# A change to a kernel

A Trainium2 kernel in raw Bass. Each change is traced through the code before it is run; then its result is given, and at the end why.

## The inputs

From the reference program:

~~~python
D_MODEL = 1024
BATCH = 1
SEQ = 1024
DEPTH = 1
CONV_WIDTH = 3
D_CONV = D_MODEL
CONV_GROUPS = 16
RET_HEADS = 4
RET_QK_DIM = D_MODEL // RET_HEADS
RET_V_DIM = 2 * D_MODEL // RET_HEADS
D_RET_QK = RET_HEADS * RET_QK_DIM
D_RET_V = RET_HEADS * RET_V_DIM
CHUNK = 128
ROPE_BASE = 10000.0
EPS = 1e-6
SPLITS = (D_CONV, D_CONV, D_CONV, D_CONV, D_RET_QK, D_RET_QK, D_RET_V, D_RET_V, D_MODEL, D_MODEL)
D_IN = sum(SPLITS)
kernel_name = "hybrid_shortconv_retention_gated_merge"
_drawn_inputs = setup_inputs
def setup_inputs(seed: int = 0) -> dict:
    key = jax.random.key(seed)
    ks = jax.random.split(key, 10)
    f32 = jnp.float32
    x = jax.random.normal(ks[0], (BATCH, SEQ, D_MODEL), f32)
    norm_g = 1.0 + 0.01 * jax.random.normal(ks[1], (DEPTH, D_MODEL), f32)
    w_in = jax.random.normal(ks[2], (DEPTH, D_MODEL, D_IN), f32) * D_MODEL ** -0.5
    conv_w = jax.random.normal(ks[3], (DEPTH, CONV_WIDTH, D_CONV), f32) * CONV_WIDTH ** -0.5
    conv_b = 0.01 * jax.random.normal(ks[4], (DEPTH, D_CONV), f32)
    w_a_out = jax.random.normal(ks[5], (DEPTH, D_CONV, D_MODEL), f32) * D_CONV ** -0.5
    w_b_out = jax.random.normal(ks[6], (DEPTH, D_RET_V, D_MODEL), f32) * D_RET_V ** -0.5
    w_o = jax.random.normal(ks[7], (DEPTH, D_MODEL, D_MODEL), f32) * D_MODEL ** -0.5
    final_g = 1.0 + 0.01 * jax.random.normal(ks[8], (D_MODEL,), f32)
    return {"x": x, "norm_g": norm_g, "w_in": w_in, "conv_w": conv_w, "conv_b": conv_b,
            "w_a_out": w_a_out, "w_b_out": w_b_out, "w_o": w_o, "final_g": final_g}
def setup_inputs(seed=0):
    import zlib
    import numpy as np
    out = dict(_drawn_inputs(seed))
    spreads = {}
    factors = {'norm_g': 6.154, 'conv_b': 200.0, 'final_g': 200.0, 'w_b_out': 8.0}
    for name, (base, spread) in spreads.items():
        noise = np.random.default_rng([zlib.crc32(name.encode()), seed]).standard_normal(out[name].shape)
        drawn = base * np.exp(spread * noise) if base else spread * noise
        out[name] = __import__('jax').numpy.asarray(drawn.astype(out[name].dtype))
    for name, factor in factors.items():
        out[name] = (out[name] * factor).astype(out[name].dtype)
    return out
~~~

## The kernel

This version passes the check below. Parts that the changes do not touch are left out, as marked.

~~~python
from contextlib import ExitStack
import numpy as np
import concourse.bass as bass
from concourse import mybir
F32 = mybir.dt.float32
F32R = mybir.dt.float32r
BF16 = mybir.dt.bfloat16
ACT = mybir.ActivationFunctionType
ALU = mybir.AluOpType
P = 128
D = 1024
T = 1024
KT = D // P
TT = T // P
BANK = 512
BANKS = 8
BLOCK = 1024
HEADS = 4
QK = D // HEADS
DQ = QK // P
V = 2 * D // HEADS
ET = V // P
CHUNK = P
EPS = 1e-6
HALF = T // 2
# ... lines 26 to 55 stand in the diff
    freq = (10000.0 ** (-(np.arange(0, QK, 2, dtype=np.float32) / np.float32(QK)).astype(np.float64)))
# ... lines 57 to 69 left out
    return rope, table.astype(np.float32), np.eye(P, dtype=np.float32)
# ... lines 71 to 77 stand in the diff
        return stack.enter_context(nc.sbuf_tensor(name, shape, dt))
    def sem(name):
        return held.enter_context(nc.semaphore(name))
    w_hi = sb(held, "w_hi", [P, RING, BLOCK], F32R)
    w_lo = sb(held, "w_lo", [P, RING, BLOCK], F32R)
    w_raw = sb(held, "w_raw", [P, RAW, BLOCK], F32)
    ident = sb(held, "ident", [P, P], F32)
# ... lines 85 to 88 left out
    rms_var, rms_scale, minus_half = (small[:, n * TT:(n + 1) * TT] for n in range(3))
    square_sum = small[:, 3 * TT:4 * TT]
    eps = small[:, 4 * TT:4 * TT + 1]
# ... lines 92 to 109 stand in the diff
            with ExitStack() as s2:
                u_pad = sb(s2, "u_pad", [P, T + CONV - 1], F32)
# ... lines 112 to 116 left out
        with ExitStack() as s:
# ... lines 118 to 123 left out
            state_hi = sb(s, "state_hi", [P, 2, DQ * V], F32R)
            state_lo = sb(s, "state_lo", [P, 2, DQ * V], F32R)
# ... lines 126 to 129 left out
            with ExitStack() as s2:
                rope_sb = sb(s2, "rope_sb", [P, 2, T], F32)
                turn_1 = sb(s2, "turn_1", [P, T], F32)
# ... lines 133 to 153 stand in the diff
        table[:, 0:P], table[:, P:P + 1], table[:, P + 1:P + 2], table[:, P + 2:P + 3], table[:, P + 3:P + 4])
    raw_in = [sem(f"raw_in{n}") for n in range(RAW)]
    hi_ready = sem("hi_ready")
    parts_ready = sem("parts_ready")
    block_done = sem("block_done")
# ... lines 159 to 178 stand in the diff
    mixed_out = sem("mixed_out")
    rope_in = sem("rope_in")
    turn_step = sem("turn_step")
# ... lines 182 to 188 stand in the diff
    state_ready = sem("state_ready")
    o_square_ready = sem("o_square_ready")
    o_var_ready = sem("o_var_ready")
# ... lines 192 to 197 stand in the diff
    merged_ready = sem("merged_ready")
# ... lines 199 to 202 left out
    last_square_ready = sem("last_square_ready")
# ... lines 204 to 209 stand in the diff
    def pair(j):
        return psum[:, 2 * j:2 * j + 2, :].rearrange("p b n -> p (b n)")
    block = held.enter_context(nc.Block())
    @block.sync
    def _(sp):
        def load_block(b, offset):
# ... lines 216 to 246 stand in the diff
        with sp.Fori(0, KT // 2) as i:
# ... lines 248 to 251 left out
                    sp.dma_start(mixed_a_d[2 * i + j // 2], mixed_a[:, j // 2, :]).then_inc(mixed_out, 16)
# ... lines 253 to 282 stand in the diff
# ... lines 283 to 290 left out
            with sp.Fori(0, YB_BLOCKS // RING - 1) as i:
                for j in range(RING):
# ... lines 293 to 302 stand in the diff
                if first + YB_BLOCKS + k + RAW + 2 < STREAM:
                    load_block(0, first + YB_BLOCKS + k)
# ... lines 305 to 326 stand in the diff
            pool.wait_ge(o_square_ready, TT * h + (n + 1))
# ... lines 328 to 330 left out
# ... lines 331 to 354 stand in the diff
            n = offset
# ... lines 356 to 387 stand in the diff
            act.wait_ge(conv_step, CONV_STEPS * c + 3)
            nc.scalar.activation(u_pad[:, CONV - 1:], pair(0), ACT.Copy).then_inc(pair_read[0], 1)
            split_hi(4 * c, CONV_0 + 3)
            split_hi(4 * c, CONV_0 + 4)
            act.wait_ge(block_done, 4 * c + (RING + CONV_0 + 3))
            act.wait_ge(conv_step, CONV_STEPS * c + 4)
            nc.scalar.activation(gate_zb[:, :], pair(2), ACT.Sigmoid).then_inc(sig_c_ready, 1)
# ... lines 395 to 421 left out
        with act.Fori(0, HEADS) as h:
            for j in range(4):
                split_hi(HEAD_BLOCKS * h, HEAD_0 + j + 2)
                if j % 2:
                    for d, part in enumerate((turn_1, turn_2)):
                        dst = (q_hi, k_hi)[j // 2]
                        act.wait_ge(turn_step, 2 * TURN_STEPS * h + (TURN_STEPS * (1 + j // 2) + (3, 5)[d]))
                        nc.scalar.activation(dst[:, d, :], part[:, :], ACT.Copy).then_inc(turn_hi_ready, 1)
            for s in range(4):
                split_hi(HEAD_BLOCKS * h, HEAD_0 + 4 + s + 2)
            for t in range(TT):
# ... lines 433 to 460 stand in the diff
            nc.scalar.activation(o_hi[:, e % RING, :], o_raw[:, e % RING, :], ACT.Copy).then_inc(o_hi_ready, 1)
        split_o_hi(0, 0)
        split_o_hi(0, 1)
        for half in range(2):
# ... lines 465 to 474 left out
            for k in range(KT):
                act.wait_ge(merged_ready, half * KT + k + 1)
                if half and k == 0:
                    act.wait_ge(block_done, RING + LAST_0 + HALF_BLOCKS)
# ... lines 479 to 486 stand in the diff
                    act.wait_ge(last_square_ready, half * OUT_TILES + t)
                nc.scalar.activation(unused_last[:, :], result[:, t, :], ACT.Square,
                                     accum_out=square_sum[:, t % 2:t % 2 + 1]).then_inc(last_square_ready, 1)
    @block.vector
    def _(dve):
        def split_lo(b, offset):
            n = offset
# ... lines 494 to 530 stand in the diff
# ... lines 531 to 535 left out
            dve.wait_ge(pair_read[0], c + (READ_CONV + 1))
            dve.wait_ge(block_done, 4 * c + (RING + CONV_0 + 2))
# ... lines 538 to 598 left out
        def score(h, n):
# ... lines 600 to 609 left out
            nc.vector.tensor_tensor(score_lo[:, n % 2, :], at[:, 0:P], score_hi[:, n % 2, :].bitcast(F32),
                                    ALU.subtract).then_inc(pair_read[0], 1)
        def new_state(h, n):
            for b in (2, 3):
                dve.wait_ge(bank_full[b], full_head(b, h, 1 + n))
            if n == 0:
                made = nc.vector.tensor_copy(state[:, :], pair(1))
            else:
# ... lines 618 to 631 stand in the diff
# ... lines 632 to 640 left out
# ... lines 641 to 666 stand in the diff
                split_lo(0, first + j + 2)
            dve.wait_ge(gates_back, 32 * (half + 1))
            n0 = half * KT
            def gated(k):
                if k < BANKS - 1:
                    dve.wait_ge(bank_full[k], full_last(k, half, 0))
# ... lines 673 to 691 left out
            for k in range(1, KT):
                add_mixed(k)
                if first + YB_BLOCKS + k + 1 < STREAM:
                    split_lo(0, first + YB_BLOCKS + k + 1)
# ... lines 696 to 701 stand in the diff
            dve.wait_ge(final_in, 16)
            def add_x(t):
                dve.wait_ge(bank_full[2 * t], full_last(2 * t, half, 1))
                if t < OUT_TILES - 1:
                    dve.wait_ge(bank_full[2 * t + 1], full_last(2 * t + 1, half, 1))
# ... lines 707 to 720 left out
    def _(pe):
        def product(dst, left, right, start, stop, l=slice(None), r=slice(None)):
            (l_hi, l_lo), (r_hi, r_lo) = left, right
# ... lines 724 to 736 stand in the diff
                    last = product(psum[:, 2 * j + part, :], (w_hi[:, slot, w], w_lo[:, slot, w]),
                                   (hi[:, k, t], lo[:, k, t]), k == 0, k == KT - 1)
            last.then_inc(block_done, 1)
        def row_blocks(b, n, read):
            for s in range(4):
                pe.wait_ge(parts_ready, b + (n + s + 1))
                slot = (n + s) % RING
                for kk in range(2):
                    k = 2 * s + kk
                    for t in range(TT):
                        if k == 0 and t % 2 == 0:
                            pe.wait_ge(pair_read[t // 2], read(t // 2))
                        rows, c = slice(t * P, (t + 1) * P), slice(kk * V, (kk + 1) * V)
                        last = product(psum[:, t, :], (h_hi[:, k, rows], h_lo[:, k, rows]),
                                       (w_hi[:, slot, c], w_lo[:, slot, c]), k == 0, k == KT - 1)
                        if k == KT - 1 and t < BANKS - 1:
# ... lines 753 to 781 stand in the diff
            return slice(n * P, (n + 1) * P)
        def scores(h, n):
            bank = n % 2
            pe.wait_ge(pair_read[0], head_read(0, h, 3 + max(n - 1, 0)))
# ... lines 786 to 801 left out
        def rows(h, n):
# ... lines 803 to 807 left out
            if n:
                pe.wait_ge(state_ready, (TT - 1) * h + n)
                for d in range(DQ):
                    c = slice(d * V, (d + 1) * V)
                    last = product(psum[:, bank, :], (q_hi[:, d, chunk(n)], q_lo[:, d, chunk(n)]),
                                   (state_hi[:, (n - 1) % 2, c], state_lo[:, (n - 1) % 2, c]), False, d == DQ - 1)
# ... lines 814 to 820 stand in the diff
            last.then_inc(bank_full[bank], 1)
        pe.wait_ge(ident_ready, 1)
        with pe.Fori(0, HEADS) as h:
            for j in range(4):
                channel_block(HEAD_BLOCKS * h, HEAD_0 + j, j, head_read(j, h, 0), h_hi, h_lo)
            row_blocks(HEAD_BLOCKS * h, HEAD_0 + 4, lambda j: head_read(j, h, 1))
# ... lines 827 to 832 stand in the diff
            for n in range(TT):
# ... lines 834 to 836 left out
                if n + 1 < TT - 1:
# ... lines 838 to 844 stand in the diff
            pe.wait_ge(o_ready, 4 * i + (half * YB_BLOCKS + e + 1))
# ... lines 846 to 855 left out
        for half in range(2):
# ... lines 857 to 880 left out
def weight_stream(w_in, w_a, w_b, w_o):
    def channels(w, c0):
        return w[:, c0:c0 + P].reshape(KT, P, P).transpose(1, 0, 2).reshape(P, BLOCK)
    def columns(w, c0):
        return [w[2 * s * P:(2 * s + 2) * P, c0:c0 + V].reshape(2, P, V).transpose(1, 0, 2).reshape(P, BLOCK)
                for s in range(4)]
# ... lines 887 to 894 stand in the diff
        blocks += [channels(w_in, ga0 + d * P), channels(w_a, d * P)]
# ... lines 896 to 901 stand in the diff
# ... lines 902 to 904 left out
    rope, table, identity = constants()
# ... lines 906 to 909 left out
        "columns": np.ascontiguousarray(np.concatenate([a.reshape(KT, P).T for a in per_tile], axis=1)),
# ... lines 911 to 923 left out
~~~

## The check

Each version is built for the chip and then run in the instruction-level simulator with its race detector on. The run must end, and the outputs must be finite and agree with the reference within bounds. A version can fail by a data race, a semaphore race, a deadlock, NaN or inf, wrong values, a read of memory that it has not written, or a refusal by the build. The simulator fills memory that was never written with NaN and refuses most reads of bytes that still belong to an earlier tile.

## Change 1, to the kernel above

~~~diff
--- before.py
+++ after.py
@@ -26,30 +26,34 @@
 CONV = 3
 RING = 4
 RAW = 2
-GB_BLOCKS, SILU_BLOCKS, CONV_BLOCKS, MIX_BLOCKS = KT, 4 * HEADS, 4 * KT, 2 * KT
-HEAD_BLOCKS, YB_BLOCKS, OUT_BLOCKS = 8, HEADS * ET, KT
-SILU_0 = GB_BLOCKS
-CONV_0 = SILU_0 + SILU_BLOCKS
+X_RING = 4
+GB_BLOCKS, CONV_BLOCKS, MIX_BLOCKS = KT, 4 * KT, 2 * KT
+HEAD_BLOCKS, YB_BLOCKS, OUT_BLOCKS = 8 + ET, HEADS * ET, KT
+SILU_0 = 8
+CONV_0 = GB_BLOCKS
 MIX_0 = CONV_0 + CONV_BLOCKS
 HEAD_0 = MIX_0 + MIX_BLOCKS
 LAST_0 = HEAD_0 + HEADS * HEAD_BLOCKS
 HALF_BLOCKS = YB_BLOCKS + OUT_BLOCKS
 STREAM = LAST_0 + 2 * HALF_BLOCKS
 READ_GB = 1
-READ_SILU = READ_GB + GB_BLOCKS // 4
-READ_CONV = READ_SILU + 2 * HEADS
+READ_CONV = READ_GB + GB_BLOCKS // 4
 READ_MIX = READ_CONV + KT
 READ_HEAD = READ_MIX + MIX_BLOCKS // 4
 RET_READS = [TT, TT - 1, TT, TT]
+HEAD_READS = [n + 4 for n in RET_READS]
+SILU_PAIR = [3, 0, 1, 2]
 def head_read(j, h, n):
-    return (3 + RET_READS[j]) * h + (READ_HEAD + n)
+    return HEAD_READS[j] * h + (READ_HEAD + n)
 def ret_read(j, h, n):
-    return head_read(j, h, 3 + n + 1)
+    return head_read(j, h, (4 if j == 3 else 3) + n + 1)
+def silu_reads(m):
+    return 4 if m == 0 else HEAD_READS[SILU_PAIR[m]]
 def last_read(j, half, n):
-    return READ_HEAD + HEADS * (3 + RET_READS[j]) + 3 * half + n
+    return READ_HEAD + HEADS * HEAD_READS[j] + 3 * half + n
 def full_head(bank, h, n):
     uses = [4, 4, TT - 1, TT - 1, 4, 4, 4, 4][bank]
-    return uses * h + n if bank == 7 else (1 + uses) * h + (HEADS + n + 1)
+    return uses * h + n if bank == 7 else (1 + uses) * h + (n + 1)
 def full_last(bank, half, n):
     return full_head(bank, HEADS, 0) + 2 * half + n
 def constants():
@@ -71,7 +75,7 @@
 def build(nc, x_t, x_rows, columns, weights, final_g, rope, head_table, identity, out):
     gate_b_d = nc.dram_tensor("gate_b_scratch", (KT, P, T), F32, kind="Internal").ap()
     mixed_a_d = nc.dram_tensor("mixed_a_scratch", (KT, P, T), F32, kind="Internal").ap()
-    silu_d = nc.dram_tensor("silu_scratch", (HEADS, TT, P, V), F32, kind="Internal").ap()
+    silu_d = nc.dram_tensor("silu_scratch", (HEADS * ET, P, T), F32, kind="Internal").ap()
     o_d = nc.dram_tensor("o_scratch", (2, HEADS * ET, P, HALF), F32, kind="Internal").ap()
     held = ExitStack()
     def sb(stack, name, shape, dt):
@@ -92,18 +96,19 @@
     psum = held.enter_context(nc.psum_tensor("psum", [P, BANKS, BANK], F32))
     def g_col(k):
         return cols[:, k:k + 1]
+    with ExitStack() as s:
+        rows_raw = sb(s, "rows_raw", [P, TT, D], F32)
+        diagonal = sb(s, "diagonal", [P, TT, P], F32)
+        ones = sb(s, "ones", [P, P], F32)
     with ExitStack() as upper:
         h_hi = sb(upper, "h_hi", [P, KT, T], F32R)
         h_lo = sb(upper, "h_lo", [P, KT, T], F32R)
         with ExitStack() as s:
-            x_raw = sb(s, "x_raw", [P, KT, T], F32)
-            squares = sb(s, "squares", [P, KT, T], F32)
-            ones = sb(s, "ones", [P, P], F32)
-            diagonal = sb(s, "diagonal", [P, TT, P], F32)
-        with ExitStack() as s:
+            xg_hi = sb(s, "xg_hi", [P, KT, T], F32R)
+            xg_lo = sb(s, "xg_lo", [P, KT, T], F32R)
+            x_raw = sb(s, "x_raw", [P, X_RING, T], F32)
             gate_b = sb(s, "gate_b", [P, 4, T], F32)
-            sig_z = sb(s, "sig_z", [P, TT, V], F32)
-            silu_z = sb(s, "silu_z", [P, TT, V], F32)
+            factors = sb(s, "factors", [P, T], F32)
         with ExitStack() as s:
             y_hi = sb(s, "y_hi", [P, KT, T], F32R)
             y_lo = sb(s, "y_lo", [P, KT, T], F32R)
@@ -133,21 +138,22 @@
                 turn_2 = sb(s2, "turn_2", [P, T], F32)
             with ExitStack() as s2:
                 state = sb(s2, "state", [P, DQ * V], F32)
-                silu_in = sb(s2, "silu_in", [P, 2, V], F32)
                 o_t = sb(s2, "o_t", [P, 2, ET, P], F32)
                 o_rows = sb(s2, "o_rows", [P, V], F32)
                 table = sb(s2, "table", [P, P + 4], F32)
                 unused = sb(s2, "unused", [P, V], BF16)
+                silu_z = sb(s2, "silu_z", [P, T], F32)
     with ExitStack() as last:
-        o_raw = sb(last, "o_raw", [P, RING, HALF], F32)
-        o_hi = sb(last, "o_hi", [P, RING, HALF], F32R)
-        o_lo = sb(last, "o_lo", [P, RING, HALF], F32R)
         m_hi = sb(last, "m_hi", [P, KT, HALF], F32R)
         m_lo = sb(last, "m_lo", [P, KT, HALF], F32R)
         merged = sb(last, "merged", [P, KT, HALF], F32)
+        result = sb(last, "result", [P, 4, D], F32)
+        o_raw = sb(last, "o_raw", [P, RING, HALF], F32)
+        silu_raw = sb(last, "silu_raw", [P, RING, HALF], F32)
+        o_hi = sb(last, "o_hi", [P, RING, HALF], F32R)
+        o_lo = sb(last, "o_lo", [P, RING, HALF], F32R)
         gate_b_in = sb(last, "gate_b_in", [P, KT, HALF], F32)
         mixed_in = sb(last, "mixed_in", [P, KT, HALF], F32)
-        result = sb(last, "result", [P, 4, D], F32)
         final_sb = sb(last, "final_sb", [P, D], F32)
         unused_last = sb(last, "unused_last", [P, D], BF16)
     decay, key_decay, xi_mean, xi, chunk_decay = (
@@ -159,20 +165,23 @@
     bank_full = [sem(f"bank_full{b}") for b in range(BANKS)]
     pair_read = [sem(f"pair_read{j}") for j in range(BANKS // 2)]
     consts_in = sem("consts_in")
-    x_in = [sem(f"x_in{k}") for k in range(KT)]
+    ident_in = sem("ident_in")
+    x_in = [sem(f"x_in{n}") for n in range(X_RING)]
+    rows_in = [sem(f"rows_in{t}") for t in range(TT)]
     pool_consts = sem("pool_consts")
     ident_ready = sem("ident_ready")
+    xg_hi_ready = sem("xg_hi_ready")
+    xg_ready = sem("xg_ready")
     squares_ready = sem("squares_ready")
-    sums_full = sem("sums_full")
+    var_ready = sem("var_ready")
     rms_ready = sem("rms_ready")
     diag_ready = sem("diag_ready")
-    rms_full = sem("rms_full")
+    factors_full = sem("factors_full")
     h_scaled = sem("h_scaled")
     h_hi_ready = sem("h_hi_ready")
-    h_ready = sem("h_ready")
+    h_ready = [sem(f"h_ready{n}") for n in range(2)]
+    gate_b_ready = sem("gate_b_ready")
     gate_b_out = sem("gate_b_out")
-    sig_z_ready = sem("sig_z_ready")
-    silu_out = sem("silu_out")
     sig_c_ready = sem("sig_c_ready")
     conv_step = sem("conv_step")
     y_ready = sem("y_ready")
@@ -182,7 +191,8 @@
     turn_hi_ready = sem("turn_hi_ready")
     v_hi_ready = sem("v_hi_ready")
     table_in = sem("table_in")
-    silu_back = [sem(f"silu_back{n}") for n in range(2)]
+    sig_z_ready = sem("sig_z_ready")
+    silu_out = sem("silu_out")
     score_made = sem("score_made")
     score_hi_ready = sem("score_hi_ready")
     state_hi_ready = sem("state_hi_ready")
@@ -192,6 +202,9 @@
     o_scale_ready = sem("o_scale_ready")
     o_out = [sem(f"o_out{n}") for n in range(2)]
     o_back = [sem(f"o_back{n}") for n in range(RING)]
+    first_back = sem("first_back")
+    silu_back = [sem(f"silu_back{n}") for n in range(RING)]
+    o_gated = sem("o_gated")
     o_hi_ready = sem("o_hi_ready")
     o_ready = sem("o_ready")
     gates_back = sem("gates_back")
@@ -204,6 +217,7 @@
     last_var_ready = sem("last_var_ready")
     last_scale_ready = sem("last_scale_ready")
     result_ready = sem("result_ready")
+    first_out = sem("first_out")
     result_out = sem("result_out")
     CONV_STEPS, TURN_STEPS = 5, 6
     OUT_TILES = HALF // P
@@ -216,31 +230,45 @@
             n = offset + RAW + 2
             sp.wait_ge(parts_ready, b + (n - RAW + 1))
             sp.dma_start(w_raw[:, n % RAW, :], weights[b + n]).then_inc(raw_in[n % RAW], 16)
-        sp.sem_inc(gate_b_out, 4 * 16)
-        sp.sem_inc(silu_out, TT * 16)
+        sp.sem_inc(silu_out, 16)
         sp.sem_inc(mixed_out, 2 * 16)
         for n in range(2):
             sp.sem_inc(o_out[n], 16)
-        sp.dma_start(x_raw[:, 0, :], x_t[0]).then_inc(x_in[0], 16)
-        sp.dma_start(ident[:, :], identity).then_inc(consts_in, 16)
+        def load_x(n):
+            sp.dma_start(x_raw[:, n % X_RING, :], x_t[n % KT]).then_inc(x_in[n % X_RING], 16)
+        def load_rows(t):
+            sp.dma_start(rows_raw[:, t, :], x_rows[t]).then_inc(rows_in[t], 16)
+        load_x(0)
         sp.dma_start(cols[:, :], columns).then_inc(consts_in, 16)
-        for k in range(1, KT):
-            sp.dma_start(x_raw[:, k, :], x_t[k]).then_inc(x_in[k], 16)
-        for n in range(RAW):
-            sp.dma_start(w_raw[:, n, :], weights[n]).then_inc(raw_in[n], 16)
-        for n in range(2):
-            load_block(0, n - 2)
-        with sp.Fori(0, GB_BLOCKS // 4) as i:
-            for j in range(4):
-                load_block(4 * i, j)
-                sp.wait_ge(pair_read[j], i + (READ_GB + 1))
-                sp.dma_start(gate_b_d[4 * i + j], gate_b[:, j, :]).then_inc(gate_b_out, 16)
-        with sp.Fori(0, HEADS) as g:
-            for s in range(4):
-                load_block(4 * g, SILU_0 + s)
-            for t in range(TT):
-                sp.wait_ge(pair_read[t // 2], 2 * g + (READ_SILU + t % 2 + 1))
-                sp.dma_start(silu_d[g, t], silu_z[:, t, :]).then_inc(silu_out, 16)
+        sp.dma_start(w_raw[:, 0, :], weights[0]).then_inc(raw_in[0], 16)
+        for k in range(1, X_RING):
+            load_x(k)
+        for k in range(X_RING, KT):
+            sp.wait_ge(xg_ready, k - X_RING + 1)
+            load_x(k)
+        sp.dma_start(w_raw[:, 1, :], weights[1]).then_inc(raw_in[1], 16)
+        sp.dma_start(ident[:, :], identity).then_inc(ident_in, 16)
+        for t in range(TT // 2):
+            load_rows(t)
+        load_block(0, -2)
+        for t in range(TT // 2, TT):
+            load_rows(t)
+        load_block(0, -1)
+        for k in range(X_RING):
+            sp.wait_ge(xg_ready, k + X_RING + 1)
+            load_x(KT + k)
+        load_block(0, 0)
+        for k in range(X_RING, KT):
+            sp.wait_ge(h_ready[k % 2], (k - X_RING) // 2 + 1)
+            load_x(KT + k)
+        for b in range(GB_BLOCKS):
+            if b:
+                load_block(0, b)
+            if b < 4:
+                sp.wait_ge(gate_b_ready, b + 1)
+            else:
+                sp.wait_ge(pair_read[b - 4], READ_GB + 2)
+            sp.dma_start(gate_b_d[b], gate_b[:, b % 4, :]).then_inc(gate_b_out, 16)
         with sp.Fori(0, KT) as c:
             for j in range(4):
                 load_block(4 * c, CONV_0 + j)
@@ -253,30 +281,41 @@
         with sp.Fori(0, HEADS) as h:
             for n in range(2):
                 sp.wait_ge(o_out[n], 64 * h + 16)
+            sp.wait_ge(silu_out, 64 * h + 16)
             sp.wait_ge(mixed_out, (2 + KT) * 16)
             sp.dma_start(rope_sb[:, :, :], rope.rearrange("c p t -> p c t")).then_inc(rope_in, 16)
-            for j in range(HEAD_BLOCKS):
+            def store_silu(m):
+                j = SILU_PAIR[m]
+                sp.wait_ge(pair_read[j], head_read(j, h, silu_reads(m)))
+                sp.dma_start(silu_d[ET * h + m], silu_z[:, :]).then_inc(silu_out, 16)
+            def store_o(n):
+                sp.wait_ge(pair_read[3], ret_read(3, h, n))
+                at = (n % 4) * P
+                sp.dma_start(o_d[n // 4].rearrange("(h e) p c -> h p e c", e=ET)[h, :, :, at:at + P],
+                             o_t[:, n % 2, :, :]).then_inc(o_out[n % 2], 16)
+            for j in range(SILU_0):
                 load_block(HEAD_BLOCKS * h, HEAD_0 + j)
                 if j == 5:
                     sp.wait_ge(turn_step, 2 * TURN_STEPS * h + 3 * TURN_STEPS)
                     sp.wait_ge(turn_hi_ready, 4 * h + 4)
                     sp.dma_start(table[:, :], head_table[h]).then_inc(table_in, 16)
-                    for n in range(2):
-                        sp.dma_start(silu_in[:, n, :], silu_d[h, n]).then_inc(silu_back[n], 16)
-            for n in range(TT):
-                if n + 2 < TT:
-                    sp.wait_ge(pair_read[2], ret_read(2, h, n))
-                    sp.dma_start(silu_in[:, n % 2, :], silu_d[h, n + 2]).then_inc(silu_back[n % 2], 16)
-                sp.wait_ge(pair_read[3], ret_read(3, h, n))
-                at = (n % 4) * P
-                sp.dma_start(o_d[n // 4].rearrange("(h e) p c -> h p e c", e=ET)[h, :, :, at:at + P],
-                             o_t[:, n % 2, :, :]).then_inc(o_out[n % 2], 16)
+            load_block(HEAD_BLOCKS * h, HEAD_0 + SILU_0)
+            store_silu(0)
+            for n in range(TT - 1):
+                store_o(n)
+            load_block(HEAD_BLOCKS * h, HEAD_0 + SILU_0 + 1)
+            store_silu(1)
+            store_o(TT - 1)
+            for m in range(2, ET):
+                load_block(HEAD_BLOCKS * h, HEAD_0 + SILU_0 + m)
+                store_silu(m)
         def load_o(half, e):
             sp.dma_start(o_raw[:, e % RING, :], o_d[half, e]).then_inc(o_back[e % RING], 16)
+            sp.dma_start(silu_raw[:, e % RING, :], silu_d[e, :, half * HALF:(half + 1) * HALF])\
+                .then_inc(silu_back[e % RING], 16)
         for n in range(2):
             sp.wait_ge(o_out[n], 64 * HEADS + 16)
-        for e in range(RING):
-            load_o(0, e)
+        sp.wait_ge(silu_out, 64 * HEADS + 16)
         for half in range(2):
             first = LAST_0 + half * HALF_BLOCKS
             at = half * HALF
@@ -293,10 +332,12 @@
                     load_block(4 * i, first + j)
                     sp.wait_ge(o_ready, 4 * i + (half * YB_BLOCKS + j + 1))
                     sp.dma_start(o_raw[:, j, :], o_d[half, 4 * i + (j + RING)]).then_inc(o_back[j], 16)
+                    sp.dma_start(silu_raw[:, j, :], silu_d[4 * i + (j + RING), :, at:at + HALF])\
+                        .then_inc(silu_back[j], 16)
             for j in range(RING):
                 load_block(0, first + YB_BLOCKS - RING + j)
             if half:
-                sp.wait_ge(result_out, 16 * OUT_TILES)
+                sp.wait_ge(first_out, 16 * OUT_TILES)
             sp.dma_start(result[:, :, :], x_rows[half * OUT_TILES:(half + 1) * OUT_TILES].rearrange("t p n -> p t n"))\
                 .then_inc(result_in, 16)
             for k in range(OUT_BLOCKS):
@@ -305,22 +346,22 @@
                 if half == 0 and k < RING:
                     sp.wait_ge(o_ready, YB_BLOCKS - RING + k + 1)
                     load_o(1, k)
-            for t in range(OUT_TILES):
-                sp.wait_ge(result_ready, half * OUT_TILES + t + 1)
-                sp.dma_start(out[half * OUT_TILES + t], result[:, t, :]).then_inc(result_out, 16)
-        sp.wait_ge(result_out, 2 * OUT_TILES * 16)
+        for t in range(OUT_TILES):
+            sp.wait_ge(result_ready, OUT_TILES + t + 1)
+            sp.dma_start(out[OUT_TILES + t], result[:, t, :]).then_inc(result_out, 16)
+        sp.wait_ge(result_out, OUT_TILES * 16)
     @block.gpsimd
     def _(pool):
         pool.memset(ones[:, :], 1.0).then_inc(pool_consts, 1)
         pool.memset(minus_half, -0.5).then_inc(pool_consts, 1)
         pool.memset(eps, EPS).then_inc(pool_consts, 1)
         pool.wait_ge(pool_consts, 3)
-        pool.wait_ge(pair_read[2], READ_GB)
+        pool.wait_ge(var_ready, 1)
         nc.gpsimd.tensor_tensor(rms_scale, rms_var, minus_half, ALU.pow).then_inc(rms_ready, 1)
-        for k in range(KT):
+        for k in range(1, KT, 2):
             pool.wait_ge(h_hi_ready, k + 1)
-            nc.gpsimd.tensor_tensor(h_lo[:, k, :], x_raw[:, k, :], h_hi[:, k, :].bitcast(F32), ALU.subtract)\
-                .then_inc(h_ready, 1)
+            nc.gpsimd.tensor_tensor(h_lo[:, k, :], x_raw[:, k % X_RING, :], h_hi[:, k, :].bitcast(F32), ALU.subtract)\
+                .then_inc(h_ready[1], 1)
         def o_factor(h, n):
             v = rms_var[:, n % 2:n % 2 + 1]
             r = rms_scale[:, n % 2:n % 2 + 1]
@@ -331,24 +372,29 @@
             nc.gpsimd.tensor_tensor(r, v, minus_half[:, 0:1], ALU.pow).then_inc(o_var_ready, 1)
             pool.wait_ge(o_var_ready, 2 * TT * h + (2 * n + 2))
             nc.gpsimd.tensor_tensor(r, r, xi, ALU.mult).then_inc(o_scale_ready, 1)
-        def state_low(h, n):
-            pool.wait_ge(state_hi_ready, (TT - 1) * h + (n + 1))
-            nc.gpsimd.tensor_tensor(state_lo[:, n % 2, :], state[:, :], state_hi[:, n % 2, :].bitcast(F32),
-                                    ALU.subtract).then_inc(state_ready, 1)
         with pool.Fori(0, HEADS) as h:
             pool.wait_ge(table_in, 16 * h + 16)
-            state_low(h, 0)
             for n in range(TT):
                 o_factor(h, n)
-                if n + 1 < TT - 1:
-                    state_low(h, n + 1)
+        pool.wait_ge(pair_read[3], ret_read(3, HEADS - 1, TT - 1))
+        for n in range(2):
+            pool.wait_ge(o_out[n], 64 + 16)
+        pool.wait_ge(silu_out, 64 + 16)
+        pool.dma_start(o_raw[:, :, :], o_d[0, 0:RING].rearrange("e p t -> p e t")).then_inc(first_back, 16)
+        pool.dma_start(silu_raw[:, :, :], silu_d[0:RING, :, 0:HALF].rearrange("e p t -> p e t")).then_inc(first_back, 16)
         for t in range(2 * OUT_TILES):
+            if t == OUT_TILES:
+                pool.wait_ge(result_ready, t)
+                pool.dma_start(out[t - 1], result[:, t - 1, :]).then_inc(first_out, 16)
             v, r = rms_var[:, t % 2:t % 2 + 1], rms_scale[:, t % 2:t % 2 + 1]
             pool.wait_ge(last_square_ready, t + 1)
             nc.gpsimd.tensor_scalar(v, square_sum[:, t % 2:t % 2 + 1], 1.0 / D, EPS, ALU.mult, ALU.add)\
                 .then_inc(last_var_ready, 1)
             pool.wait_ge(last_var_ready, t + 1)
             nc.gpsimd.tensor_tensor(r, v, minus_half[:, 0:1], ALU.pow).then_inc(last_scale_ready, 1)
+            if 1 <= t < OUT_TILES:
+                pool.wait_ge(result_ready, t)
+                pool.dma_start(out[t - 1], result[:, t - 1, :]).then_inc(first_out, 16)
     @block.scalar
     def _(act):
         def split_hi(b, offset):
@@ -356,32 +402,41 @@
             act.wait_ge(raw_in[n % RAW], 8 * b + 16 * (n // RAW + 1))
             act.wait_ge(block_done, b + (n + 1))
             nc.scalar.activation(w_hi[:, n % RING, :], w_raw[:, n % RAW, :], ACT.Copy).then_inc(hi_ready, 1)
+        act.wait_ge(consts_in, 16)
         for k in range(KT):
-            act.wait_ge(x_in[k], 16)
-            nc.scalar.activation(squares[:, k, :], x_raw[:, k, :], ACT.Square).then_inc(squares_ready, 1)
-        act.wait_ge(consts_in, 32)
+            act.wait_ge(x_in[k % X_RING], 16 * (k // X_RING + 1))
+            nc.scalar.activation(xg_hi[:, k, :], x_raw[:, k % X_RING, :], ACT.Copy, scale=g_col(k))\
+                .then_inc(xg_hi_ready, 1)
+            if k == 0:
+                split_hi(0, 0)
+        split_hi(0, 1)
+        act.wait_ge(ident_in, 16)
         nc.scalar.activation(ident_r[:, :], ident[:, :], ACT.Copy).then_inc(ident_ready, 1)
-        split_hi(0, 0)
-        split_hi(0, 1)
+        for t in range(TT):
+            act.wait_ge(rows_in[t], 16)
+            nc.scalar.activation(rows_raw[:, t, :], rows_raw[:, t, :], ACT.Square,
+                                 accum_out=square_sum[:, t:t + 1]).then_inc(squares_ready, 1)
+            if t == TT // 2:
+                split_hi(0, 2)
+        split_hi(0, 3)
+        def scaled_gate(j):
+            act.wait_ge(pair_read[j], READ_GB + 1)
+            nc.scalar.activation(gate_b[:, j, :], gate_b[:, j, :], ACT.Sigmoid).then_inc(gate_b_ready, 1)
         for k in range(KT):
+            if k == 2:
+                split_hi(0, 4)
+                scaled_gate(0)
             act.wait_ge(h_scaled, k + 1)
-            nc.scalar.activation(h_hi[:, k, :], x_raw[:, k, :], ACT.Copy).then_inc(h_hi_ready, 1)
-        act.wait_ge(h_ready, KT)
-        with act.Fori(0, GB_BLOCKS // 4) as i:
-            for j in range(4):
-                split_hi(4 * i, j + 2)
-                act.wait_ge(block_done, 4 * i + (RING + j + 1))
-                act.wait_ge(gate_b_out, 64 * i + 64)
-                nc.scalar.activation(gate_b[:, j, :], pair(j), ACT.Sigmoid).then_inc(pair_read[j], 1)
-        with act.Fori(0, HEADS) as g:
-            for s in range(4):
-                split_hi(4 * g, SILU_0 + s + 2)
-            for t in range(TT):
-                if t < BANKS - 1:
-                    act.wait_ge(bank_full[t], g + 1)
-                else:
-                    act.wait_ge(block_done, 4 * g + (RING + SILU_0 + 4))
-                nc.scalar.activation(sig_z[:, t, :], psum[:, t, :], ACT.Sigmoid).then_inc(sig_z_ready, 1)
+            nc.scalar.activation(h_hi[:, k, :], x_raw[:, k % X_RING, :], ACT.Copy).then_inc(h_hi_ready, 1)
+        split_hi(0, 5)
+        for j in range(1, 4):
+            scaled_gate(j)
+        for j in range(4):
+            split_hi(0, 4 + j + 2)
+            act.wait_ge(block_done, RING + 4 + j + 1)
+            act.wait_ge(gate_b_out, 64)
+            nc.scalar.activation(gate_b[:, j, :], pair(j), ACT.Sigmoid).then_inc(pair_read[j], 1)
+        act.wait_ge(gate_b_out, 16 * KT)
         with act.Fori(0, KT) as c:
             split_hi(4 * c, CONV_0 + 2)
             act.wait_ge(block_done, 4 * c + (RING + CONV_0 + 1))
@@ -433,28 +488,40 @@
                 if t < BANKS - 1:
                     act.wait_ge(bank_full[t], full_head(t, h, 0))
                 else:
-                    act.wait_ge(block_done, HEAD_BLOCKS * h + (RING + HEAD_0 + HEAD_BLOCKS))
+                    act.wait_ge(block_done, HEAD_BLOCKS * h + (RING + HEAD_0 + SILU_0))
                 nc.scalar.activation(v_hi[:, t, :], psum[:, t, :], ACT.Copy).then_inc(v_hi_ready, 1)
             score_parts(h, 0)
             score_parts(h, 1)
+            act.wait_ge(table_in, 16 * h + 16)
+            def silu_sigmoid(m):
+                split_hi(HEAD_BLOCKS * h, HEAD_0 + SILU_0 + m + 2)
+                act.wait_ge(block_done, HEAD_BLOCKS * h + (RING + HEAD_0 + SILU_0 + m + 1))
+                act.wait_ge(silu_out, 64 * h + (16 * m + 16))
+                nc.scalar.activation(silu_z[:, :], pair(SILU_PAIR[m]), ACT.Sigmoid).then_inc(sig_z_ready, 1)
+            silu_sigmoid(0)
             state_parts(h, 0)
-            act.wait_ge(table_in, 16 * h + 16)
             for n in range(TT):
                 if n + 2 < TT:
                     score_parts(h, n + 2)
+                o_bank = psum[:, 4 + n % 2, :]
                 act.wait_ge(bank_full[4 + n % 2], full_head(4, h, 1 + n // 2))
                 if n:
                     act.wait_ge(o_square_ready, TT * h + n)
-                nc.scalar.activation(unused[:, :], psum[:, 4 + n % 2, :], ACT.Square,
-                                     scale=xi_mean, accum_out=square_sum[:, n % 2:n % 2 + 1])\
-                    .then_inc(o_square_ready, 1)
+                nc.scalar.activation(unused[:, :], o_bank, ACT.Square, scale=xi_mean,
+                                     accum_out=square_sum[:, n % 2:n % 2 + 1]).then_inc(o_square_ready, 1)
                 if n + 1 < TT - 1:
                     state_parts(h, n + 1)
                 if n:
                     o_back_copy(h, n - 1)
+                act.wait_ge(o_scale_ready, TT * h + (n + 1))
+                nc.scalar.activation(o_rows[:, :], o_bank, ACT.Copy, scale=rms_scale[:, n % 2:n % 2 + 1])\
+                    .then_inc(pair_read[2], 1)
+            silu_sigmoid(1)
             o_back_copy(h, TT - 1)
+            for m in range(2, ET):
+                silu_sigmoid(m)
         def split_o_hi(i, e):
-            act.wait_ge(o_back[e % RING], 16 * i + 16 * (e // RING + 1))
+            act.wait_ge(o_gated, 4 * i + (e + 1))
             if e >= RING:
                 half, tile = divmod(e - RING, YB_BLOCKS)
                 act.wait_ge(block_done, 4 * i + (RING + LAST_0 + half * HALF_BLOCKS + tile + 1))
@@ -479,8 +546,9 @@
                 nc.scalar.activation(m_hi[:, k, :], merged[:, k, :], ACT.Copy).then_inc(m_hi_ready, 1)
                 if first + YB_BLOCKS + k + 2 < STREAM:
                     split_hi(0, first + YB_BLOCKS + k + 2)
-                if half == 0 and k >= OUT_BLOCKS - 2:
-                    split_o_hi(0, YB_BLOCKS + k - (OUT_BLOCKS - 2))
+            if half == 0:
+                split_o_hi(0, YB_BLOCKS)
+                split_o_hi(0, YB_BLOCKS + 1)
             for t in range(OUT_TILES):
                 act.wait_ge(pair_read[t], last_read(t, half, 3))
                 if half or t:
@@ -494,37 +562,53 @@
             dve.wait_ge(hi_ready, b + (n + 1))
             nc.vector.tensor_tensor(w_lo[:, n % RING, :], w_raw[:, n % RAW, :], w_hi[:, n % RING, :].bitcast(F32),
                                     ALU.subtract).then_inc(parts_ready, 1)
-        for j in (0, 1, 3):
+        for j in range(3):
             dve.sem_inc(pair_read[j], 1)
         dve.sem_inc(conv_step, CONV_STEPS)
         dve.sem_inc(turn_step, TURN_STEPS)
-        split_lo(0, 0)
+        dve.wait_ge(consts_in, 16)
+        for k in range(KT):
+            dve.wait_ge(xg_hi_ready, k + 1)
+            nc.vector.scalar_tensor_tensor(xg_lo[:, k, :], x_raw[:, k % X_RING, :], g_col(k),
+                                           xg_hi[:, k, :].bitcast(F32), ALU.mult, ALU.subtract)\
+                .then_inc(xg_ready, 1)
+            if k == 0:
+                split_lo(0, 0)
         split_lo(0, 1)
-        dve.wait_ge(sums_full, 1)
-        nc.vector.tensor_scalar(rms_var, psum[:, 5, 0:TT], 1.0 / D, EPS, ALU.mult, ALU.add)\
-            .then_inc(pair_read[2], 1)
+        split_lo(0, 2)
+        dve.wait_ge(squares_ready, TT)
+        nc.vector.tensor_scalar(rms_var, square_sum, 1.0 / D, EPS, ALU.mult, ALU.add).then_inc(var_ready, 1)
+        split_lo(0, 3)
         dve.wait_ge(rms_ready, 1)
-        dve.wait_ge(consts_in, 32)
+        dve.wait_ge(ident_in, 16)
         for t in range(TT):
             nc.vector.tensor_scalar(diagonal[:, t, :], ident[:, :], rms_scale[:, t:t + 1], None, ALU.mult)\
                 .then_inc(diag_ready, 1)
-        dve.wait_ge(rms_full, 2)
+        dve.wait_ge(factors_full, 2)
+        nc.vector.tensor_copy(factors[:, :], pair(3)).then_inc(pair_read[3], 1)
+        def scaled_gate(j):
+            dve.wait_ge(block_done, RING + j + 1)
+            nc.vector.tensor_tensor(gate_b[:, j, :], pair(j), factors[:, :], ALU.mult).then_inc(pair_read[j], 1)
+        def h_low(k):
+            dve.wait_ge(h_hi_ready, k + 1)
+            nc.vector.tensor_tensor(h_lo[:, k, :], x_raw[:, k % X_RING, :], h_hi[:, k, :].bitcast(F32), ALU.subtract)\
+                .then_inc(h_ready[0], 1)
+        dve.wait_ge(pair_read[3], READ_GB)
         for k in range(KT):
-            nc.vector.scalar_tensor_tensor(x_raw[:, k, :], x_raw[:, k, :], g_col(k), pair(3),
+            dve.wait_ge(x_in[k % X_RING], 32 + 16 * (k // X_RING + 1))
+            nc.vector.scalar_tensor_tensor(x_raw[:, k % X_RING, :], x_raw[:, k % X_RING, :], g_col(k), factors[:, :],
                                            ALU.mult, ALU.mult).then_inc(h_scaled, 1)
-        with dve.Fori(0, GB_BLOCKS // 4) as i:
-            for j in range(4):
-                split_lo(4 * i, j + 2)
-        with dve.Fori(0, HEADS) as g:
-            for s in range(4):
-                split_lo(4 * g, SILU_0 + s + 2)
-            dve.wait_ge(silu_out, TT * 16 * g + TT * 16)
-            for t in range(TT):
-                dve.wait_ge(sig_z_ready, TT * g + (t + 1))
-                nc.vector.tensor_tensor(silu_z[:, t, :], psum[:, t, :], sig_z[:, t, :], ALU.mult)\
-                    .then_inc(pair_read[t // 2], 1)
-        dve.wait_ge(gate_b_out, 64 + 16 * KT)
-        dve.wait_ge(silu_out, TT * 16 * (HEADS + 1))
+            if k == 1:
+                scaled_gate(0)
+                split_lo(0, 4)
+            if k % 2:
+                h_low(k - 1)
+        split_lo(0, 5)
+        for j in range(1, 4):
+            scaled_gate(j)
+        for j in range(4):
+            split_lo(0, 4 + j + 2)
+        dve.wait_ge(gate_b_out, 16 * KT)
         nc.vector.memset(u_pad[:, 0:CONV - 1], 0.0)
         with dve.Fori(0, KT) as c:
             def step(n):
@@ -618,14 +702,10 @@
                 dve.wait_ge(state_ready, (TT - 1) * h + n)
                 made = nc.vector.scalar_tensor_tensor(state[:, :], state[:, :], chunk_decay, pair(1), ALU.mult, ALU.add)
             made.then_inc(pair_read[1], 1)
-        def gated_rows(h, n):
-            dve.wait_ge(o_scale_ready, TT * h + (n + 1))
-            dve.wait_ge(silu_back[n % 2], 64 * h + 16 * (n // 2 + 1))
-            if n:
-                dve.wait_ge(bank_full[6 + (n - 1) % 2], full_head(6 + (n - 1) % 2, h, 1 + (n - 1) // 2))
-            nc.vector.scalar_tensor_tensor(o_rows[:, :], psum[:, 4 + n % 2, :], rms_scale[:, n % 2:n % 2 + 1],
-                                           silu_in[:, n % 2, :], ALU.mult, ALU.mult)\
-                .then_inc(pair_read[2], 1)
+        def state_low(h, n):
+            dve.wait_ge(state_hi_ready, (TT - 1) * h + (n + 1))
+            nc.vector.tensor_tensor(state_lo[:, n % 2, :], state[:, :], state_hi[:, n % 2, :].bitcast(F32),
+                                    ALU.subtract).then_inc(state_ready, 1)
         with dve.Fori(0, HEADS) as h:
             for j in range(4):
                 split_lo(HEAD_BLOCKS * h, HEAD_0 + j + 2)
@@ -641,26 +721,47 @@
             dve.wait_ge(table_in, 16 * h + 16)
             score(h, 0)
             score(h, 1)
+            def silu_product(m):
+                j = SILU_PAIR[m]
+                split_lo(HEAD_BLOCKS * h, HEAD_0 + SILU_0 + m + 2)
+                dve.wait_ge(sig_z_ready, ET * h + (m + 1))
+                nc.vector.tensor_tensor(silu_z[:, :], pair(j), silu_z[:, :], ALU.mult).then_inc(pair_read[j], 1)
+            silu_product(0)
             new_state(h, 0)
+            state_low(h, 0)
             for n in range(TT):
                 if n + 2 < TT:
                     score(h, n + 2)
                 if n + 1 < TT - 1:
                     new_state(h, n + 1)
-                gated_rows(h, n)
+                    state_low(h, n + 1)
+            for m in range(1, ET):
+                silu_product(m)
         def split_o_lo(i, e):
             dve.wait_ge(o_hi_ready, 4 * i + (e + 1))
             nc.vector.tensor_tensor(o_lo[:, e % RING, :], o_raw[:, e % RING, :], o_hi[:, e % RING, :].bitcast(F32),
                                     ALU.subtract).then_inc(o_ready, 1)
+        def gate_o(i, e):
+            n = e % RING
+            if e < RING:
+                dve.wait_ge(first_back, 32)
+            else:
+                dve.wait_ge(o_back[n], 16 * i + 16 * (e // RING))
+                dve.wait_ge(silu_back[n], 16 * i + 16 * (e // RING))
+            nc.vector.tensor_tensor(o_raw[:, n, :], o_raw[:, n, :], silu_raw[:, n, :], ALU.mult).then_inc(o_gated, 1)
+        gate_o(0, 0)
+        gate_o(0, 1)
         split_o_lo(0, 0)
         split_o_lo(0, 1)
         for half in range(2):
             first, e0 = LAST_0 + half * HALF_BLOCKS, half * YB_BLOCKS
             for j in range(2):
+                gate_o(0, e0 + j + 2)
                 split_lo(0, first + j + 2)
                 split_o_lo(0, e0 + j + 2)
             with dve.Fori(0, YB_BLOCKS // RING - 1) as i:
                 for j in range(2, 2 + RING):
+                    gate_o(i, e0 + j + 2)
                     split_lo(4 * i, first + j + 2)
                     split_o_lo(i, e0 + j + 2)
             for j in range(YB_BLOCKS - 2, YB_BLOCKS):
@@ -696,6 +797,8 @@
                 merged_lo(k)
             if half == 0:
                 split_lo(0, first + YB_BLOCKS + OUT_BLOCKS + 1)
+                gate_o(0, YB_BLOCKS)
+                gate_o(0, YB_BLOCKS + 1)
                 split_o_lo(0, YB_BLOCKS)
                 split_o_lo(0, YB_BLOCKS + 1)
             dve.wait_ge(result_in, 16 * (half + 1))
@@ -724,13 +827,13 @@
             nc.tensor.matmul(dst, l_hi, r_hi, start=start, stop=False)
             nc.tensor.matmul(dst, l_hi, r_lo, start=False, stop=False)
             return nc.tensor.matmul(dst, l_lo, r_hi, start=False, stop=stop)
-        def channel_block(b, n, j, read, hi, lo, arriving=False):
+        def channel_block(b, n, j, read, hi, lo, arrived=None):
             pe.wait_ge(parts_ready, b + (n + 1))
             pe.wait_ge(pair_read[j], read)
             slot = n % RING
             for k in range(KT):
-                if arriving:
-                    pe.wait_ge(h_ready, k + 1)
+                if arrived:
+                    pe.wait_ge(*arrived(k))
                 w = slice(k * P, (k + 1) * P)
                 for part in range(2):
                     t = slice(part * BANK, (part + 1) * BANK)
@@ -753,29 +856,25 @@
                             last.then_inc(bank_full[t], 1)
                 last.then_inc(block_done, 1)
         pe.sem_inc(block_done, RING)
-        pe.wait_ge(pool_consts, 2)
-        for k in range(KT):
-            pe.wait_ge(squares_ready, k + 1)
-            for t in range(TT):
-                last = nc.tensor.matmul(psum[:, 5, t:t + 1], squares[:, k, t * P:(t + 1) * P], ones[:, 0:1],
-                                        start=(k == 0 and t == 0), stop=(k == KT - 1), skip_group_check=True)
-        last.then_inc(sums_full, 1)
-        for part in range(2):
-            pe.wait_ge(diag_ready, (part + 1) * TT // 2)
-            nc.tensor.matmul(psum[:, 6 + part, :], ones[:, :],
-                             diagonal[:, part * TT // 2:(part + 1) * TT // 2, :].rearrange("p t n -> p (t n)"),
-                             start=True, stop=True).then_inc(rms_full, 1)
-        with pe.Fori(0, GB_BLOCKS // 4) as i:
-            for j in range(4):
-                channel_block(4 * i, j, j, i + READ_GB, h_hi, h_lo, arriving=j == 0)
-        with pe.Fori(0, HEADS) as g:
-            row_blocks(4 * g, SILU_0, lambda j: 2 * g + READ_SILU)
+        for j in range(4):
+            channel_block(0, j, j, READ_GB, xg_hi, xg_lo, (lambda k: (xg_ready, k + 1)) if j == 0 else None)
+            if j == 2:
+                pe.wait_ge(pool_consts, 3)
+                for part in range(2):
+                    pe.wait_ge(diag_ready, (part + 1) * TT // 2)
+                    nc.tensor.matmul(psum[:, 6 + part, :], ones[:, :],
+                                     diagonal[:, part * TT // 2:(part + 1) * TT // 2, :].rearrange("p t n -> p (t n)"),
+                                     start=True, stop=True).then_inc(factors_full, 1)
+        for j in range(4):
+            channel_block(0, 4 + j, j, READ_GB + 1, h_hi, h_lo,
+                          (lambda k: (h_ready[k % 2], k // 2 + 1)) if j == 0 else None)
         with pe.Fori(0, KT) as c:
             for j in range(4):
                 channel_block(4 * c, CONV_0 + j, j, c + READ_CONV, h_hi, h_lo)
-        pe.wait_ge(y_ready, KT)
         with pe.Fori(0, KT // 2) as i:
             for j in range(4):
+                if j == 1:
+                    pe.wait_ge(y_ready, KT)
                 hi, lo = (y_hi, y_lo) if j % 2 else (h_hi, h_lo)
                 channel_block(4 * i, MIX_0 + j, j, i + READ_MIX, hi, lo)
         def chunk(n):
@@ -814,7 +913,7 @@
             last.then_inc(bank_full[bank], 1)
         def transposed(h, n):
             bank = 6 + n % 2
-            pe.wait_ge(pair_read[3], head_read(3, h, 3 + max(n - 1, 0)))
+            pe.wait_ge(pair_read[3], head_read(3, h, 4 + max(n - 1, 0)))
             pe.wait_ge(pair_read[2], ret_read(2, h, n))
             for e in range(ET):
                 last = nc.tensor.transpose(psum[:, bank, e * P:(e + 1) * P], o_rows[:, e * P:(e + 1) * P], ident[:, :])
@@ -827,6 +926,10 @@
             pe.wait_ge(turn_step, 2 * TURN_STEPS * h + 3 * TURN_STEPS)
             scores(h, 0)
             scores(h, 1)
+            def silu_block(m):
+                j = SILU_PAIR[m]
+                channel_block(HEAD_BLOCKS * h, HEAD_0 + SILU_0 + m, j, head_read(j, h, silu_reads(m) - 1), h_hi, h_lo)
+            silu_block(0)
             for j in range(BANKS // 2):
                 pe.wait_ge(pair_read[j], head_read(j, h, 3))
             update(h, 0)
@@ -838,7 +941,10 @@
                     update(h, n + 1)
                 if n:
                     transposed(h, n - 1)
+            silu_block(1)
             transposed(h, TT - 1)
+            silu_block(2)
+            silu_block(3)
         def o_block(i, half, e, start, stop):
             n = LAST_0 + half * HALF_BLOCKS + e
             pe.wait_ge(parts_ready, 4 * i + (n + 1))
@@ -887,8 +993,6 @@
     b0, c0, x0, z0, q0, k0 = (n * D for n in range(6))
     v0, zb0, ga0, gb0 = 6 * D, 8 * D, 10 * D, 11 * D
     blocks = [channels(w_in, gb0 + d * P) for d in range(KT)]
-    for h in range(HEADS):
-        blocks += columns(w_in, zb0 + h * V)
     for c in range(KT):
         blocks += [channels(w_in, at + c * P) for at in (c0, x0, z0, b0)]
     for d in range(KT):
@@ -896,6 +1000,7 @@
     for h in range(HEADS):
         blocks += [channels(w_in, at + h * QK + d * P) for at in (q0, k0) for d in range(DQ)]
         blocks += columns(w_in, v0 + h * V)
+        blocks += [channels(w_in, zb0 + h * V + e * P) for e in range(ET)]
     ends = [w_b[e * P:(e + 1) * P] for e in range(YB_BLOCKS)] + [w_o[k * P:(k + 1) * P] for k in range(OUT_BLOCKS)]
     return np.ascontiguousarray(np.stack(blocks + ends + ends))
 def kernel(x, norm_g, w_in, conv_w, conv_b, w_a_out, w_b_out, w_o, final_g):
~~~

### Trace

1. Hunks in order.
 - Constants: SiLU weight blocks move into each head, `HEAD_BLOCKS` 8→12, `CONV_0` 8, `HEAD_READS` = [12,11,12,12].
 - Buffers: `rows_raw`, `diagonal`, `ones` get a scope under `h_hi`/`h_lo`; `xg_hi/lo`, a four-slot `x_raw` and `factors` are new; `silu_z` becomes [P,T]; `silu_raw` is new; `last` is reordered.
 - Semaphores: `h_ready` is split in two; `xg_ready`, `gate_b_ready`, `o_gated`, `first_back`, `first_out` and others are new.
 - SP, Pool, ACT, DVE, PE: new opening phase, SiLU inside the heads, `state_low` on DVE, `o_rows` on ACT, first `o` loads and first output stores on Pool.
 - Host: weight order.

2. Space in the opening. Upper: h 65536, xg 65536, `x_raw` 16384, `gate_b` 16384, `factors` 4096 = 167936 B. Held: weights 40960, `ident` and `ident_r` 1024, columns and small roughly 300. The total is near 210220 against about 208 KiB (as the Trainium skill's SBUF page gives for usable space). About 2.5 KiB remains, unless the left-out declarations 85-88 hold something larger. In `last`, the sum is 134 KiB. In retention, `silu_z` (4 KiB) replaces `silu_in` (4 KiB).

3. Aliases at the start. `rows_raw` covers `h_hi`; `diagonal` covers `h_lo[0]`; `ones` covers the start of `h_lo[1]`. Can h be written early? `h_hi[0]` waits `h_scaled` 1, which follows `factors_full` 2 and thus all squares and both diagonal matmuls. `h_low(0)` and Pool's k=1 follow `h_hi_ready`. All old readers have ended.

4. The x ring. Slot 0 gets n=0,4,8,12, bringing `x_in[0]` to 16,32,48,64. Load 4 waits `xg_ready` 1; load 8 waits 5; load 12 waits `h_ready[0]` 1. DVE waits 32+16=48 for k=0 and 64 for k=4. Slot 3, last trip: load 15 waits `h_ready[1]` 2, which is Pool's k=3. Each reload follows the last read of the slot.

5. Does the opening deadlock? DVE splits 0..2, waits the squares, makes the variance, splits 3, and waits `factors_full`. PE reaches the diagonal matmuls after blocks 0,1,2, needing parts 3. Block 3 waits `pair_read[3]` 1, given by the `factors` copy. At k=1 DVE waits `block_done` 5 (block 0), then `hi_ready` 5; ACT issues `split_hi(0, 4)` at its k=2 before waiting `h_scaled` 3. Its raw block n=4 was loaded by `load_block(0, 0)` after parts 3. Raw block 5 is loaded after `gate_b_ready` 1, raised by ACT at k=2. Split 5 comes after the h loop on both engines. No cycle.

6. Gate counts. Pairs 0-2 start at 1; `scaled_gate` takes each to 2, the second sigmoid to 3 = `READ_CONV`. ACT's second sigmoid overwrites `gate_b` only at `gate_b_out` 64, and stores 4..7 depend on `pair_read[b - 4]` 3, so they cannot feed that 64. Both ACT and DVE wait 128 before conv buffers take the region; store 7 follows block 7, hence every `h_ready`, hence Pool's last `x_raw` read. Ordered.

7. Arithmetic. Squares summed per token row give `square_sum[:, t]`, the layout of the old sums. `ones` times `diagonal` puts rms of each token on all partitions. The gate is (x·g)W times rms. `xg_lo` is x·g minus `xg_hi`. The values agree with the former path.

8. Head numbering. `HEAD_0` = 8+32+16 = 56, `LAST_0` = 104, both multiples of four, so slots hold. Splits per head run +2..+5, +6..+9, then SiLU +10..+13; the next head starts at 12+2 = 14. The blocks are four q/k, four v, four z = 12.

9. Pair counts. Pair 3: 3 reads, SiLU 0 makes 4, transposes make 5..12. `transposed` n=2 waits 5, the read of n=0 from bank 6. Pairs 0,1,2 reach 11,10,11 before `silu_block` 1,2,3, equal to `silu_reads(m) - 1`. `full_head` drops `HEADS`, which matched the removed SiLU row uses of `bank_full`.

10. Could the SiLU tail stall? SP loads +11 at j=7, +12 after split 10, +13 after split 11. ACT `silu_sigmoid(1)` needs raw +11, PE block +9 and `silu_out` 32 for h=0: the preset 16 plus store 0. PE's block needs pair 0 at 11, not the last transpose. Then `o_back_copy` frees `store_o(7)`. For m=3, split +13 uses the raw block loaded before store 1. It closes.

11. `silu_z` may alias the turn buffers. ACT waits `table_in` first, whose DMA waited `turn_step` and `turn_hi_ready`. In the next head the rope load waits `silu_out` 64h+16, 80 at h=1, all four stores. The first wait inside the turn code is left out.

12. Moved state and row work. `state_low(n)` waits `state_hi_ready`; ACT reaches `state_parts(n)` after the square of n-1, whose bank proves `rows(n-1)` finished with the old slot. ACT writes `o_rows` after `o_back_copy(n-1)`; that copy's body is left out, but it consumes the transposes. Both reads of `o_bank` are on ACT, so these two reads cannot collide there. PSUM copies by ACT with a [P,1] scale are legal per the skill's ScalarE page.

13. Pool's early load. `o_raw` and `silu_raw` lie at 64-80 KiB from the base, above h, which SiLU blocks 2 and 3 still read. Pool waits `pair_read[3]` at the last transpose read, so all head-3 retention matmuls have ended. Is 80 on `o_out` and `silu_out` enough, with totals of 272? The sources are e=0..3, all head 0, and the preset 16 plus 64 is exactly its stores. The two loads share `first_back`, but the reader waits the full 32.

14. `gate_o`. e=4 waits `o_back[0]` 16, its first SP load; e=16 waits 64: three loads in half 0 plus `load_o(1, 0)`. At DVE step J the SP load for e=J+2 needs the split of first+J, already done. For half 1 both ACT and DVE moved to after the output-block splits, so `o_gated` 17 is reachable. Reloads of both raw buffers follow `o_ready`.

15. Output. Pool stores 0..2 at t=1..3 after computing that t's scale, and 3 at t=4 before waiting on half 1. `first_out` 64 then lets SP refill `result`. SP stores half 1 and waits 64.

16. The riskiest access is Pool's DMA into `o_raw` while head 3 still runs; `pool.wait_ge(pair_read[3], ret_read(3, HEADS - 1, TT - 1))` closes it. The narrow opening space total is the other risk. No fault was found, so the forecast is a pass.

Verdict before the run: it passes the check (chance of passing: 82 in 100).

### Result

The version passed the check.

## Why change 1 passed

A near version deadlocked:

~~~text
DeadlockException: Deadlock detected!
simulate(): machine quiescent with 45 timeline(s) still parked — deadlock:
  core 0 I-1231: parked on SemWait { wait: SyncWait { sync_type: semaphore, id: 104, ant_name: Some("block_done"), wait_mode: sem_ge_reg, wait_value: None, wait_reg: Some("Activation_tmp_1228") }, receive_overhead_ns: 8 }
  core 0 I-2070: parked on SemWait { wait: SyncWait { sync_type: semaphore, id: 153, ant_name: Some("v_hi_ready"), wait_mode: sem_ge_reg, wait_value: None, wait_reg: Some("DVE_tmp_2067") }, receive_overhead_ns: 7 }
[cut]
~~~

From that version to this one (the hunks that bear on the fault; 8 others are left out):

~~~diff
--- before.py
+++ after.py
@@ -488,5 +489,5 @@
                     act.wait_ge(bank_full[t], full_head(t, h, 0))
                 else:
-                    act.wait_ge(block_done, HEAD_BLOCKS * h + (RING + HEAD_0 + HEAD_BLOCKS))
+                    act.wait_ge(block_done, HEAD_BLOCKS * h + (RING + HEAD_0 + SILU_0))
                 nc.scalar.activation(v_hi[:, t, :], psum[:, t, :], ACT.Copy).then_inc(v_hi_ready, 1)
             score_parts(h, 0)
~~~

The riskiest place was the last value tile in each head. `HEAD_BLOCKS` grew from 8 to 12, and ACT waits on `block_done` for tile 7. The line that keeps it right is `act.wait_ge(block_done, HEAD_BLOCKS * h + (RING + HEAD_0 + SILU_0))`. In head 0 that is 4+56+8 = 68, reached when the eight q, k and v blocks end.

The near version added `HEAD_BLOCKS` there, so it waited for 72, all four SiLU blocks included. By then ACT has issued splits only to offset +9, and splits +10 to +13 come later in its own program. At most ten blocks of the head have weights, so `block_done` cannot pass 70. It likely stops at 68, since `silu_block(0)` needs three reads of pair 3, and the third, after the tile 7 copy, does not come.

The message fits: ACT is parked on `block_done`, and DVE on `v_hi_ready`, which that missing copy raises. The tile and the head are likely, because the wait values sit in registers.

The rule comes from the code: a wait must not count work that needs later instructions of the waiting engine.

A second stall would be likely if `split_o_hi` had stayed inside the `k` loop, where it stood before change 1 (the near version's lines there are not printed).

On a chip. No chip run of this version is shown, and a pass in the simulator leaves that open.

The trace in hindsight. The forecast was right, but no step tested the deciding wait with `SILU_0`. Step 8 recounted the block numbers (56, 104, 12 per head) and step 10 the SiLU tail, both correctly, yet neither recounted ACT's 68.

Step 14 says "both ACT and DVE moved to after the output-block splits". Only ACT moved; DVE's `split_o_lo(0, YB_BLOCKS)` already stood there, and the change adds the two `gate_o` calls before it.

Steps 2, 11 and 12 rest partly on left-out lines: the held declarations, the first wait of the turn code, and the body of `o_back_copy`. The result settles these doubts for the simulator's check, the space total included.

To carry over. When blocks are appended to a loop body and its block-count constant grows, recount every `block_done` wait that used that constant as the end of an earlier phase, and check that the waiting engine has already issued every split the count needs.
